# A change to a kernel

A Trainium2 kernel in Tile. Each change is traced through the code before it is run; then its result is given, and at the end why.

## The inputs

From the reference program:

~~~python
D_MODEL = 1024
BATCH = 1
SEQ = 512
DEPTH = 1
DEC_BATCH = 8
DEC_SEQ = 1
PAST_LEN = 4096
PAGE_SIZE = 128
CONV_W = 4
D_RNN = 1280
RG_BLOCK = 128
RG_BLOCKS = D_RNN // RG_BLOCK
RG_C = 8.0
GDN_HEADS = 8
GDN_DK = 128
GDN_DV = 128
GDN_KW = GDN_HEADS * GDN_DK
GDN_VW = GDN_HEADS * GDN_DV
GDN_CONV_C = 2 * GDN_KW + GDN_VW
GDN_CHUNK = 64
MLA_HEADS = 8
Q_LORA = 384
KV_LORA = 256
QK_NOPE = 64
QK_ROPE = 32
V_HEAD = 128
MLA_VW = MLA_HEADS * V_HEAD
MLA_SCALE = (QK_NOPE + QK_ROPE) ** -0.5
ROPE_BASE = 10000.0
Q_BLOCK = 128
D_FF = ((8 * D_MODEL // 3 + 255) // 256) * 256
N_BRANCH = 3
IN_SIZES = (D_RNN, D_RNN, GDN_CONV_C, GDN_VW, GDN_HEADS, GDN_HEADS, Q_LORA, KV_LORA + QK_ROPE, N_BRANCH * D_MODEL)
N_IN = sum(IN_SIZES)
EPS = 1e-6
kernel_name = 'hybrid_rglru_gdn_mla_adaln_step'
~~~

The reference program's inputs, by name, type and shape:

~~~text
x_prompt: float32 [1, 512, 1024]
x_sample: float32 [8, 1, 1024]
cache_ckv: float32 [1, 320, 128, 256]
cache_krope: float32 [1, 320, 128, 32]
state_rg_conv: float32 [1, 8, 3, 1280]
state_rg_h: float32 [1, 8, 1280]
state_gdn_conv: float32 [1, 8, 3, 3072]
state_gdn_S: float32 [1, 8, 8, 128, 128]
page_table: int32 [8, 32]
c_prompt: float32 [1, 1024]
c_sample: float32 [8, 1024]
w_ada: float32 [1, 1024, 6144]
b_ada: float32 [1, 6144]
g_norm1: float32 [1, 1024]
g_norm2: float32 [1, 1024]
w_in: float32 [1, 1024, 10416]
rg_conv_w: float32 [1, 4, 1280]
rg_conv_b: float32 [1, 1280]
rg_wa: float32 [1, 10, 128, 128]
rg_ba: float32 [1, 1280]
rg_wx: float32 [1, 10, 128, 128]
rg_bx: float32 [1, 1280]
rg_lambda: float32 [1, 1280]
gdn_conv_w: float32 [1, 4, 3072]
gdn_A_log: float32 [1, 8]
gdn_dt_bias: float32 [1, 8]
gdn_norm_g: float32 [1, 128]
mla_q_norm_g: float32 [1, 384]
w_uq: float32 [1, 384, 768]
mla_kv_norm_g: float32 [1, 256]
w_ukv: float32 [1, 256, 1536]
w_rg_proj: float32 [1, 1280, 1024]
w_gdn_proj: float32 [1, 1024, 1024]
w_mla_proj: float32 [1, 1024, 1024]
w_o: float32 [1, 1024, 1024]
w_ffn_in: float32 [1, 1024, 5632]
w_ffn_out: float32 [1, 2816, 1024]
g_final: float32 [1024]
~~~

## The kernel

This version passes the check below. Parts that the changes do not touch are left out, as marked.

~~~python
from contextlib import ExitStack, nullcontext
from itertools import chain, islice, product
import numpy as np
import concourse.bass as bass
import concourse.tile as tile
from concourse import mybir
F32 = mybir.dt.float32
F32R = mybir.dt.float32r
BF16 = mybir.dt.bfloat16
I32 = mybir.dt.int32
AF = mybir.ActivationFunctionType
ALU = mybir.AluOpType
# ... lines 13 to 19 left out
NT = 2 * HB
CW = 544
EPS = 1e-6
H = 8
SCALE = float(96 ** -0.5)
# ... lines 25 to 29 left out
for _name, _w in (("gn1", 8), ("gn2", 8), ("gf", 8), ("bada", 48), ("rgw", 40), ("rgb", 10), ("rba", 10),
                  ("rbx", 10), ("lam", 10), ("gw", 96), ("alog", 8), ("dtb", 8), ("gng", 1), ("qng", 3),
                  ("kng", 2), ("h0", 80), ("cT", 72)):
    _PRM[_name] = (_n, _w)
    _n += _w
NPRM = _n
_CST = {}
_n = 0
for _name, _w in (("ident", 128), ("ones", 128), ("neg", 128), ("css", 2),
                  ("eps", 4), ("eye8", 64), ("selkr", 128), ("sele", 128), ("selo", 128), ("mj", 4),
                  ("s9", 9), ("h16", 2), ("rep", 128), ("nlo", 2), ("s8", 8)):
# ... lines 41 to 48 stand in the diff
VBUF = 5
DL = 8
GL = 5
FILL = (4, 4, 3, 1, 3)
def view2(t):
    return t.rearrange("p (a b) -> p a b", a=2)
def pr(t):
    return view2(t)[:, :, 0:256]
def sm(t):
# ... lines 58 to 64 left out
def build(tc, I, O):
    with ExitStack() as es:
        emit(es, tc, I, O)
def emit(es, tc, I, O):
    nc = tc.nc
    V, A, G, TE, SP = nc.vector, nc.scalar, nc.gpsimd, nc.tensor, nc.sync
    def pool(name, **kw):
        return tc.tile_pool(name=name, bufs=1, reuse_waits="tile", **kw)
    cp = es.enter_context(tc.tile_pool(name="cst", bufs=1))
    wp = es.enter_context(tc.tile_pool(name="wp", bufs=2))
    dr = es.enter_context(tc.tile_pool(name="dr", bufs=1, space=DRAM))
    cst = cp.tile([128, NCST], F32, name="cst")
    prm = cp.tile([128, NPRM], F32, name="prm")
    SP.dma_start(prm, I["prm"])
    def C(n):
        a, w = _CST[n]
        return cst[:, a:a + w]
    def Pm(n):
        a, w = _PRM[n]
        return prm[:, a:a + w]
    ident, ones = C("ident"), C("ones")
    e1 = C("eps")[:, 0:1]
    e2 = C("eps")[:, 1:2]
    zero1 = C("eps")[:, 3:4]
# ... lines 89 to 94 left out
    def s_tile(tag="s"):
        return bank.get(tag, bank["pool"]).tile([128, 512], F32, tag=tag, name=tag, bufs=bank["bufs"][tag])
    def P2(t):
        return t[:, :, 0:HB]
    queue = [SP]
    def load(src, n, p=wp, bufs=2):
        raw = p.tile([128, 1024], F32, tag="raw", name="raw", bufs=bufs)
        queue[0].dma_start(raw[:, :n], src)
        return raw
    def split(raw, n, p=wp, bufs=2):
        hi = p.tile([128, 1024], F32R, tag="whi", name="whi", bufs=bufs)
        lo = p.tile([128, 1024], F32R, tag="wlo", name="wlo", bufs=bufs)
        A.activation(hi[:, :n], raw[:, :n], AF.Copy)
# ... lines 108 to 111 left out
    def gemm(pt, ws, xs, nk, k0=0, start=True, stop=True, halves=((0, 1),), ks=None):
# ... lines 113 to 119 left out
    def hilo(p, src, tag, bufs=None):
# ... lines 121 to 123 left out
        A.activation(hi, src, AF.Copy)
        V.tensor_tensor(lo, src, hi, ALU.subtract)
        return hi, lo
    mod = cp.tile([128, 48, 9], F32, name="mod")
    sc = cp.tile([128, 8, 32], F32, name="sc")
    ab1 = cp.tile([128, 8, 9], F32, name="ab1")
    ab2 = cp.tile([128, 8, 9], F32, name="ab2")
    cT = Pm("cT").rearrange("p (k n) -> p k n", k=8)
    G.memset(sc, 0.0)
    A.activation(ab1, cT, AF.Tanh, scale=0.5)
    V.scalar_tensor_tensor(sc[:, :, 0:9], ab1, 1.0, cT, ALU.add, ALU.mult)
    V.tensor_scalar(sc[:, :, 0:9], sc[:, :, 0:9], 0.5, None, ALU.mult)
    def ada_a(i, p, bufs):
        wa = [p.tile([128, 1024], F32, tag="wa", name="wa", bufs=bufs) for _ in range(2)]
        for r in range(2):
            SP.dma_start(wa[r], I["w_ada"][i, r])
        pt = s_tile()
        for r in range(2):
            w = wa[r].rearrange("p (t n) -> p t n", t=4)
            for j in range(4):
                TE.matmul(pt[32 * j:32 * j + 32, 0:256], sc[:, 4 * r + j, :], w[:, j, :], start=r == 0, stop=r == 1)
        md = p.tile([128, 256], F32, tag="md", name="md", bufs=2)
        A.activation(md, pt[:, 0:256], AF.Copy)
        return md
    def ada_b(i, md):
        p2 = s_tile()
# ... lines 150 to 157 stand in the diff
        for i, c in enumerate((0, 128, 132)):
            TE.matmul(pt[:, i:i + 1], ss[:, o + c:o + c + 128], ones[:, 0:1], start=True, stop=True)
        r = p.tile([128, 2, 3], F32, tag="r3", name="r3", bufs=2)
        A.activation(r[:, 0], pt[:, 0:3], AF.Sqrt, scale=1.0 / n, bias=e1)
        V.reciprocal(r[:, 1], r[:, 0])
        for i, (c, w) in enumerate(((0, 128), (128, 128), (256, 4))):
            TE.matmul(rs[:, c:c + w], r[:, 1, i:i + 1].to_broadcast([128, 128]), ident[:, 128 - w:128],
                      start=True, stop=True)
        return rs[:, 0:HB]
    def sum_squares(p, tiles, tag, bufs, w=NT):
# ... lines 168 to 175 left out
    def rstd(p, n, ss, tag, bufs, w=NT, tiles=None):
        rs = p.tile([128, w], F32, tag=tag, name="rs", bufs=bufs)[:, 0:NT]
        for a in range(2):
            A.activation(rs[:, a * HB:(a + 1) * HB], rstd_half(ss, n, a, p, tiles and tiles()), AF.Copy)
        return rs
    def modulate(p, xt, rs, ab, sh, hi, lo, k):
# ... lines 182 to 184 left out
        A.activation(pr(hf), pr(xn), AF.Identity, scale=ab[:, k, 0:1], bias=sh[:, k, 0:1])
# ... lines 186 to 188 left out
        A.activation(hi, hf, AF.Copy)
# ... lines 190 to 192 left out
    Qst = cp.tile([96, 3, 8, 32], F32, name="Qst")
# ... lines 194 to 197 left out
    V.tensor_scalar(gng, Pm("gng"), 0.5, None, ALU.mult)
    osf = cp.tile([128, 8, 8], F32, name="osf")
    omS = cp.tile([128, 8, 8], F32, name="omS")
    G.memset(Qst, 0.0)
    d_cq = dr.tile([3, 128, NT], F32, name="d_cq")
# ... lines 203 to 207 left out
    with ExitStack() as pha:
# ... lines 209 to 211 left out
        with ExitStack() as sub:
# ... lines 213 to 215 left out
            for k in range(8):
                SP.dma_start(xt[k], I["xT"][k])
            SP.dma_start(cst, I["cst"])
# ... lines 219 to 223 left out
            for k in range(8 + 2):
                if k < 8:
                    mds[k] = ada_a(k, p0, 12)
                if 1 <= k < 9:
                    ada_b(k - 1, mds.pop(k - 1))
# ... lines 229 to 268 left out
        with ExitStack() as sub:
            pa = sub.enter_context(pool("pa"))
            psum(sub, "psa", mm=2, s=2, c=2)
            def tg_tile(name):
                return pa.tile([128, CW], F32, tag="tg", name=name, bufs=4)
            def cw_tile(name):
                return pa.tile([128, CW], F32, tag="cw", name=name, bufs=6)
# ... lines 276 to 297 left out
            SP.dma_start(ct[64:128, 0:NT], I["csk"])
            pt = win_gemm(0)
            kr = tg_tile("kr")
            A.activation(view2(kr[:, 0:NT])[0:64], P2(pt)[0:64], AF.Copy)
            V.tensor_tensor(view2(kr[:, 0:NT])[64:128], P2(pt)[64:128], view2(ct[:, 0:NT])[64:128], ALU.mult)
            ab = pa.tile([64, 8], F32, name="ab")
            V.tensor_copy(ab.rearrange("p (a b) -> p a b", a=2), sm(kr[:, 0:NT])[0:64])
            pt = s_tile()
            for c in range(4):
                TE.transpose(pt[:, c * 64:(c + 1) * 64], kr[0:64, off(c):off(c) + 128], ident[0:64, 0:64])
            TE.transpose(pt[0:8, 256:320], ab, ident[0:64, 0:64])
            ptv = pt[:, 0:320].rearrange("p (c u h) -> p c u h", c=5, u=2)[:, :, :, 0:8]
            sx = pa.tile([128, 4, 50], F32, name="sx")
            bx = pa.tile([128, 5, 8], F32, name="bx")
            G.memset(sx[:, 3], 0.0)
            G.memset(bx[:, 4], 0.0)
            x5 = sx[:, 3, 0:40].rearrange("p (c h) -> p c h", c=5)
            dtb = Pm("dtb").unsqueeze(1)
            V.tensor_tensor(x5[:, 0:4], ptv[:, 0:4, 0], dtb.to_broadcast([128, 4, 8]), ALU.add)
            V.tensor_tensor(x5[0:8, 4], ptv[0:8, 4, 0], Pm("dtb")[0:8], ALU.add)
            A.activation(bx[:, 0:4], ptv[:, 0:4, 1], AF.Tanh, scale=0.5)
            A.activation(bx[0:8, 4], ptv[0:8, 4, 1], AF.Tanh, scale=0.5)
            V.tensor_scalar(gb[:, :, 1], bx[:, 0:4], 0.5, 0.5, ALU.mult, ALU.add)
            V.tensor_scalar(egS[:, 1], bx[0:8, 4], -0.5, -0.5, ALU.mult, ALU.add)
            V.tensor_scalar(sx[:, 3, 40:50], Pm("lam"), -1.0, None, ALU.mult)
            sp = softplus(sx[:, 3], [sx[:, i] for i in range(3)])
            V.tensor_scalar(lc[:, 0], sp[:, 40:50], -4.0, None, ALU.mult)
            V.tensor_scalar(lc[:, 1], sp[:, 40:50], 2.0, None, ALU.mult)
            nea = pa.tile([128, 8], F32, name="nea")
            A.activation(nea, Pm("alog"), AF.Exp)
            gx = sx[:, 0, 0:40].rearrange("p (c h) -> p c h", c=5)
            V.scalar_tensor_tensor(gx, sp[:, 0:40].rearrange("p (c h) -> p c h", c=5), -1.0,
                                   nea.unsqueeze(1).to_broadcast([128, 5, 8]), ALU.mult, ALU.mult)
            A.activation(egS[:, 0], gx[0:8, 4], AF.Exp)
            tri = pa.tile([128, 128], F32, tag="jk", name="tri", bufs=2)
            V.tensor_scalar(tri, C("neg"), -1.0, None, ALU.is_ge)
            pt = s_tile()
# ... lines 335 to 338 left out
            pt = s_tile()
            for c in range(4):
                TE.transpose(pt[0:8, c * 128:(c + 1) * 128], gb[:, c, 0, :], ident)
            A.activation(R, pt[0:8, :], AF.Copy)
            d_R = dr.tile([8, 512], F32, name="d_R")
            SP.dma_start(d_R, R)
            def rotary_key():
                pk = mm_tile()
                for a in range(2):
                    TE.matmul(pk[:, a, 0:HB], C("selkr")[64:128, :], kr[64:128, a * HB:(a + 1) * HB], start=True, stop=True)
                kf = tg_tile("kf")[:, 0:NT]
                A.activation(view2(kf), P2(pk), AF.Copy)
                SP.dma_start(O["krope"], kf[0:32, :])
                SP.dma_start(d_kr.rearrange("p (a b) -> p a b", a=2), pr(kf))
                V.tensor_copy(kns[64:96, 2].rearrange("p (a b) -> p a b", a=2), sm(kf)[64:96])
            def latent(lo, n, gname, dst, small, out):
                um = []
                for i in range(n):
                    pt = win_gemm(lo + i)
                    u = cw_tile("um")[:, 0:NT]
                    A.activation(view2(u), P2(pt), AF.Copy)
                    um.append(u)
                rs = rstd(pa, 128 * n, sum_squares(pa, um, "tg", 4, CW), "tg", 4, CW)
                for i in range(n):
                    V.scalar_tensor_tensor(um[i], um[i], Pm(gname)[:, i:i + 1], rs, ALU.mult, ALU.mult)
                    SP.dma_start(dst[i], um[i])
                    if out is not None:
# ... lines 366 to 399 stand in the diff
                                     d_ck.rearrange("c p n -> (c p) n")[96 * t:96 * t + n, a * HB + 256:a * HB + 260])
            gst = pa.tile([128, 24, 35], F32, name="gst")
            nbg = pa.tile([128, 24, 27], F32, name="nbg")
            SP.dma_start(gst, I["st_gdn"])
            def b4(t):
                return t.rearrange("p (c i) -> p c i", c=4)
            gw = Pm("gw").rearrange("p (n j) -> p n j", j=4)
            def rsqrt4(x, name):
                y = pa.tile([128, 2, 4], F32, tag="rsq", name=name, bufs=4)
# ... lines 409 to 411 left out
                for _ in range(4):
# ... lines 413 to 416 left out
            def g_tile(tag, bufs):
                return pa.tile([128, 512], F32, tag=tag, name=tag, bufs=bufs)
            def sm_tile(tag, n, bufs):
                return pa.tile([128, n], F32, tag=tag, name=tag, bufs=bufs)
            def prepare(p):
                hs, qkv = [], []
                Np = pa.tile([128, 8, 128], F32, tag="Np", name="Np", bufs=2)
                for u in range(2):
                    hd = 2 * p + u
                    qk = pa.tile([128, 2, CW], F32, tag="qk", name="qk", bufs=4)
                    vf = pa.tile([128, CW], F32, tag="vf", name="vf", bufs=2)
                    pg = g_tile("pg", 2)
                    SP.dma_start(pg, d_R[hd:hd + 1].to_broadcast([128, 512]))
                    qkv.append((qk, vf, pg))
                    for w in (1, 2, 0):
                        n = 3 * hd + w
                        pt = win_gemm(6 + n)
                        y = conv(pa, pt, gst[:, n], gw[:, n], zero1, nbg[:, n], cw_tile("cy"))
                        th = cw_tile("th")
                        A.activation(th, y, AF.Tanh, scale=0.5)
                        dst = vf if w == 2 else qk[:, w]
                        V.scalar_tensor_tensor(dst, th, 1.0, y, ALU.add, ALU.mult)
                        G.tensor_copy(G3[:, w, hd, :], dst[:, 0:32:4])
                for u, (qk, vf, pg) in enumerate(qkv):
                    hd = 2 * p + u
                    E = g_tile("E", 1)
                    for c in range(4):
                        V.scalar_tensor_tensor(E[:, c * 128:(c + 1) * 128], pg[:, c * 128:(c + 1) * 128],
                                               gb[:, c, 0, hd:hd + 1], C("neg"), ALU.subtract, ALU.add)
                    A.activation(E, E, AF.Exp)
                    gl = pa.tile([128, 2, 4], F32, tag="gl", name="gl", bufs=4)
                    V.tensor_copy(gl[:, 0], pg[:, 127:512:128])
                    V.tensor_tensor(gl[:, 1], gl[:, 0], gb[:, :, 0, hd], ALU.subtract)
                    A.activation(gl, gl, AF.Exp)
                    st = pa.tile([128, 4, 4], F32, tag="st", name="st", bufs=4)
                    jk = sm_tile("jk", 128, 2)
                    pq = s_tile()
                    for c in range(4):
                        TE.transpose(pq[:, c * 128:(c + 1) * 128], qk[:, 0, 32 + c * 128:160 + c * 128], ident)
                    for c in range(4):
                        A.activation(jk, pq[:, c * 128:(c + 1) * 128], AF.Square, accum_out=st[:, 0, c:c + 1])
                    ptk, ptv = s_tile(), s_tile()
                    for c in range(4):
                        TE.transpose(ptk[:, c * 128:(c + 1) * 128], qk[:, 1, 32 + c * 128:160 + c * 128], ident)
                    for c in range(4):
                        TE.transpose(ptv[:, c * 128:(c + 1) * 128], vf[:, 32 + c * 128:160 + c * 128], ident)
# ... lines 463 to 468 left out
                    V.tensor_tensor(st[:, 3], st[:, 3], gb[:, :, 1, hd], ALU.mult)
                    kdec, vs, At = g_tile("kdec", 4), g_tile("vs", 4), g_tile("At", 4)
                    V.tensor_tensor(b4(kdec), b4(ptk), gl[:, 1].unsqueeze(2).to_broadcast([128, 4, 128]), ALU.mult)
# ... lines 472 to 493 left out
            def c_tile(tag, n):
                return pa.tile([128, 8, n], F32, tag=tag, name=tag, bufs=1)
# ... lines 496 to 522 left out
            def double(p, N, Z6):
# ... lines 524 to 532 left out
                pb = s_tile("c")
# ... lines 534 to 550 left out
                for q in (0, 64):
                    a, b = slice(q, q + 32), slice(q + 32, q + 64)
                    pb = s_tile("c")
# ... lines 554 to 564 left out
                a, b = slice(0, 64), slice(64, 128)
                B2 = pa.tile([128, 8, 64], F32, tag="B2", name="B2", bufs=1)
                pb = s_tile("c")
                for c in range(8):
                    TE.matmul(pb[b, c * 64:(c + 1) * 64], N[a, c, b], Y64[:, c], start=True, stop=True)
                A.activation(B2[b], pb[b, 0:512].rearrange("p (c j) -> p c j", c=8), AF.Copy)
                pz = s_tile("c")
# ... lines 572 to 575 left out
            def chunks(p, Z, hs):
                S, os_ = [None, None], [g_tile("o", 2) for _ in range(2)]
                for c in range(4):
                    sl = slice(c * 128, (c + 1) * 128)
                    fl = slice(32 + c * 128, 160 + c * 128)
                    pu = [s_tile("c") for _ in range(2)]
# ... lines 582 to 588 left out
                    for u in range(2):
                        TE.matmul(pu[u][:, 128:256], Z[:, 4 * u + c], rhs[u], start=True, stop=True)
                        x = sm_tile("U", 128, 3)
                        V.tensor_scalar(x, pu[u][:, 128:256], hs[u][1][:, 3, c:c + 1], None, ALU.mult)
                        U.append(x)
                    for u in range(2):
# ... lines 595 to 600 left out
                        Sn.append(x)
                    for u in range(2):
                        po = s_tile()
                        if c:
                            TE.matmul(po[:, 0:128], hs[u][0][:, 0, fl], S[u], start=True, stop=True)
                            x = sm_tile("os", 128, 2)
                            A.activation(x, po[:, 0:128], AF.Copy, scale=eg[:, 0, c, 2 * p + u:2 * p + u + 1])
                        TE.matmul(po[:, 128:256], hs[u][5][:, sl], U[u], start=True, stop=True)
                        if c:
                            V.tensor_tensor(os_[u][:, sl], x, po[:, 128:256], ALU.add)
                        else:
                            A.activation(os_[u][:, sl], po[:, 128:256], AF.Copy)
                    S = Sn
                for u in range(2):
                    o, st = os_[u], hs[u][1]
                    SP.dma_start(O["gS_p"][:, 2 * p + u, :], S[u])
                    sr = pa.tile([128, 4], F32, tag="sr", name="sr", bufs=2)
# ... lines 618 to 623 left out
                    for c in range(4):
                        A.activation(o[:, c * 128:(c + 1) * 128], o[:, c * 128:(c + 1) * 128], AF.Copy, scale=ro[:, c:c + 1])
                return os_
            def zgate(hd, o):
                pt = win_gemm(30 + hd)
                tz = tg_tile("tz")[:, 0:NT]
                A.activation(view2(tz), P2(pt), AF.Tanh, scale=0.5)
                V.scalar_tensor_tensor(view2(tz), view2(tz), 1.0, P2(pt), ALU.add, ALU.mult)
                G.tensor_copy(zz_s[:, hd, :].rearrange("p (a b) -> p a b", a=2), sm(tz))
                pt = s_tile()
                for c in range(4):
                    TE.transpose(pt[:, c * 128:(c + 1) * 128], o[:, c * 128:(c + 1) * 128], ident)
                V.scalar_tensor_tensor(pr(tz), view2(pt), gng, pr(tz), ALU.mult, ALU.mult)
                SP.dma_start(d_og[hd].rearrange("p (a b) -> p a b", a=2), pr(tz))
# ... lines 638 to 644 stand in the diff
            fill(FILL[4])
            for p in range(4):
                Z = double(p, Np, Z6)
                os_ = chunks(p, Z, hs)
                if p < 3:
                    Np, hs = prepare(p + 1)
                    Z6 = diagonal(p + 1, Np)
# ... lines 652 to 658 stand in the diff
                    sample_queries(cqs)
                fill(FILL[p])
            SP.dma_start(O["gconv"], nbg)
        def lru_steps(p):
            def tg_tile(name):
                return p.tile([128, CW], F32, tag="tg", name=name, bufs=4)
            def cw_tile(name):
                return p.tile([128, CW], F32, tag="cw", name=name, bufs=6)
            rst = p.tile([128, 10, 35], F32, name="rst")
            nbr = p.tile([128, 10, 27], F32, name="nbr")
            A.dma_start(rst, I["st_rg"])
            hout = p.tile([128, 10, 9], F32, name="hout")
            rw4 = Pm("rgw").rearrange("p (n j) -> p n j", j=4)
            hb = p.tile([128, 2, 10], F32, name="hb")
            V.tensor_scalar(hb[:, 0], Pm("rba"), 0.5, None, ALU.mult)
            V.tensor_scalar(hb[:, 1], Pm("rbx"), 0.5, None, ALU.mult)
            h0 = Pm("h0").rearrange("p (n s) -> p n s", n=10)
            lru_x, lru_h = {}, {}
            def lru_a(n):
                pt = win_gemm(38 + n)
                xc = conv(p, pt, rst[:, n], rw4[:, n], Pm("rgb")[:, n:n + 1], nbr[:, n],
                          p.tile([128, CW], F32, tag="xc", name="xc", bufs=2))
                rgr = p.tile([128, 256], F32, tag="rgr", name="rgr", bufs=1)
                SP.dma_start(rgr, I["w_rg2"][n])
                lru_x[n] = xc, hilo(p, rgr, "rgw", bufs=1), hilo(p, xc, "xc", bufs=2)
            def lru_b(n):
                xc, (wh, wl), (xh, xl) = lru_x.pop(n)
                tt = []
                for w in range(2):
                    sl = slice(w * 128, w * 128 + 128)
                    t_ = cw_tile(f"t{w}")
                    for a in range(2):
                        ca = slice(a * 272, (a + 1) * 272)
                        pw = s_tile()
                        for i, (a_, b_) in enumerate(((wh, xh), (wh, xl), (wl, xh))):
                            TE.matmul(pw[:, 0:272], a_[:, sl], b_[:, ca], start=i == 0, stop=i == 2)
                        A.activation(t_[:, ca], pw[:, 0:272], AF.Tanh, scale=0.5, bias=hb[:, w, n:n + 1])
                    tt.append(t_)
                tr, ti = tt
                ex, th = cw_tile("ex"), cw_tile("th")
# ... lines 699 to 707 left out
                V.tensor_tensor_scan(hs[:, 32:CW], th[:, 32:CW], ti[:, 32:CW], 0.0, ALU.mult, ALU.add)
# ... lines 709 to 711 left out
                G.tensor_copy(hout[:, n, 0:1], hs[:, CW - 1:CW])
                lru_h[n] = hs
            def lru_c(n):
# ... lines 715 to 724 left out
                SP.dma_start(d_ro[n], ge)
            lru_a(0)
            yield
            for n in range(10):
                if n < 9:
                    lru_a(n + 1)
                    yield
# ... lines 732 to 736 left out
        def delta_samples(pz):
# ... lines 738 to 765 left out
            for t in range(2):
# ... lines 767 to 776 left out
                for j in range(4):
                    hd = 4 * t + j
# ... lines 779 to 783 left out
                for j in range(4):
                    hd = 4 * t + j
# ... lines 786 to 814 left out
                for a in range(2):
# ... lines 816 to 818 left out
                    for j in range(4):
                        hd = 4 * t + j
# ... lines 821 to 843 left out
        pb = smp.enter_context(pool("pb", side="right"))
        pss = smp.enter_context(tc.tile_pool(name="pss", bufs=1, space=PSUM, side="right", reuse_waits="tile"))
        def a_tile(tag):
            return pss.tile([128, 512], F32, tag=tag, name=tag)
# ... lines 848 to 860 left out
        def sample_part(g, part, st, opt):
            SC = pb.tile([128, 1024], F32, tag="SC", name="SC", bufs=2)
            mx = pb.tile([128, 8], F32, tag="mx", name="mx", bufs=2)
            for blk in range(4):
# ... lines 865 to 878 left out
                po = a_tile("sp")
                for t in range(3):
                    for j in range(4):
                        TE.matmul(po[32 * j:32 * j + 32, 0:256], Qst[:, t, 4 * g + j, :], cts[j][:, :, t, :],
                                  start=t == 0, stop=t == 2)
                V.reduce_max(mx[:, blk:blk + 1], po[:, 0:256], axis=AX.X)
                A.activation(SC[:, blk * 256:(blk + 1) * 256], po[:, 0:256], AF.Copy)
                yield
# ... lines 887 to 890 left out
            pa = a_tile("sa")
            for tg in range(4):
                if tg % 2 == 0:
                    vts = []
                    for j in range(4):
                        vt = pb.tile([128, 1024], F32, tag="cv", name="cv", bufs=VBUF)
                        G.indirect_dma_start(vt, None, I["ckv2"], bass.IndirectOffsetOnAxis(
                            ap=vix[:, (4 * g + j) * 4 + part, tg // 2:tg // 2 + 1], axis=0))
                        vts.append(vt)
                ptp = a_tile("sp")
                for t in range(2):
                    TE.transpose(ptp[:, t * 128:(t + 1) * 128], SCv[:, tg * 2 + t], ident)
                PTt = pb.tile([128, 256], F32, tag="PT", name="PT", bufs=2)
                A.activation(PTt, ptp[:, 0:256], AF.Copy)
                for t in range(2):
                    o = (tg % 2 * 2 + t) * 256
                    for j in range(4):
                        TE.matmul(pa[32 * j:32 * j + 32, 0:256], PTt[:, t * 128 + 32 * j:t * 128 + 32 * j + 32],
                                  vts[j][:, o:o + 256], start=tg == 0 and t == 0, stop=tg == 3 and t == 1)
                if tg < 3:
                    yield
            A.activation(opt[:, part], pa[:, 0:256], AF.Copy)
            yield
        def sample_group(g):
            st = pb.tile([128, 4, 8], F32, tag="stt", name="st", bufs=2)
            opt = pb.tile([128, 5, 256], F32, tag="opt", name="opt")
            for part in range(4):
                yield from sample_part(g, part, st, opt)
            uv = [pb.tile([128, 1024], F32, tag="cv", name="uv", bufs=VBUF) for _ in range(2)]
            for c in range(2):
                SP.dma_start(uv[c], I["w_uv"][c])
            pn = a_tile("sa")
            for t in range(3):
                for j in range(4):
                    TE.matmul(pn[32 * j:32 * j + 32, 0:4], Qst[:, t, 4 * g + j, :], kns[:, t, 4 * g:4 * g + 4],
                              start=t == 0, stop=t == 2)
            n4 = pb.tile([128, 4], F32, tag="n4", name="n4", bufs=2)
            V.tensor_tensor(n4, pn[:, 0:4], C("mj"), ALU.mult)
            V.reduce_sum(st[:, 0, 4:5], n4, axis=AX.X)
            G.memset(st[:, 1, 4:5], 1.0)
            pbk = a_tile("sp")
            cb = pb.tile([128, 2, 128], F32, tag="PT", name="cb", bufs=2)
            for c in range(2):
                V.tensor_copy(cb[:, c].rearrange("p (j n) -> p j n", j=4),
                              ckv_s[:, c, 4 * g:4 * g + 4].unsqueeze(2).to_broadcast([128, 4, 32]))
                TE.matmul(pbk[:, c * 128:(c + 1) * 128], cb[:, c], ident, start=True, stop=True)
            A.activation(opt[:, 4], pbk[:, 0:256], AF.Copy)
# ... lines 938 to 942 left out
            V.reciprocal(st[:, 3, 3:4], st[:, 3, 2:3])
            V.tensor_scalar(st[:, 2, 0:5], st[:, 2, 0:5], st[:, 3, 3:4], None, ALU.mult)
            ol = opt[:, 0]
            V.tensor_scalar(ol, ol, st[:, 2, 0:1], None, ALU.mult)
            for i in range(1, 5):
                V.scalar_tensor_tensor(ol, opt[:, i], st[:, 2, i:i + 1], ol, ALU.mult, ALU.add)
            yield
            pt = a_tile("sp")
# ... lines 951 to 965 stand in the diff
            due[0] += n
            for _ in islice(samples, int(due[0])):
                pass
            due[0] -= int(due[0])
        with ExitStack() as sub:
            psum(sub, "psz", mm=2, s=2)
            pz = sub.enter_context(pool("pz"))
            dl = delta_samples(pz)
            for i, _ in enumerate(lru_steps(pz)):
                if i >= DL:
                    for _ in islice(dl, 1):
                        pass
                steps(STEPS[3])
                if i % GL == GL - 1:
                    for d in islice(gates, 1):
                        gate(d, pz.tile([128, CW], F32, tag="tg", name="gt", bufs=4)[:, 0:NT])
            for _ in dl:
                pass
            for d in gates:
                gate(d, pz.tile([128, CW], F32, tag="tg", name="gt", bufs=4)[:, 0:NT])
                steps(STEPS[0])
    d_om = dr.tile([8, 128, 512], F32, name="d_om")
    with ExitStack() as sub:
# ... lines 989 to 992 left out
        def values(lat):
            uvs = [wload(I["w_uv"][c], 1024) for c in range(2)]
            for b in range(4):
# ... lines 996 to 1002 left out
                A.activation(view2(vv[:, b]), pt, AF.Copy)
# ... lines 1004 to 1013 left out
        with ExitStack() as sub2:
            pl = sub2.enter_context(pool("pl"))
            psum(sub2, "psl", mm=2, s=1)
            csq = pl.tile([128, 2, 512], F32, name="csq")
            krp = pl.tile([128, 512], F32, name="krp")
            lat = {}
            for nm, src, n in (("ck", d_ck, 2), ("cq", d_cq, 3)):
                for i in range(n):
                    f = pl.tile([128, NT], F32, tag="bf", name="bf", bufs=2)
                    SP.dma_start(f, src[i])
                    lat[nm, i] = hilo(pl, f, f"{nm}{i}", bufs=1)
            SP.dma_start(csq, I["csq"])
            SP.dma_start(krp, d_kr)
            V.tensor_copy(mbf[:, 0], ident)
            pt = s_tile()
            TE.transpose(pt[:, 0:128], C("neg"), ident)
            V.tensor_copy(mbf[:, 1], pt[:, 0:128])
            values(lat)
            for p in range(4):
                pt = lat_gemm(lat, wload(I["w_uk"][p], 256), 0, "ck", 2)
                kt = ph.tile([128, 2, 512], F32, name=f"kt{p}")
                for u in range(2):
                    lo_, hi_ = slice(64 * u, 64 * u + 64), slice(64 - 64 * u, 128 - 64 * u)
                    A.activation(view2(kt[lo_, u]), pt[lo_, :, 0:256], AF.Copy)
# ... lines 1038 to 1046 left out
        pp = sub.enter_context(pool("pp"))
# ... lines 1048 to 1064 left out
        def attend(p, b, Ps, po):
            n = 128 * (b + 1)
            for u in range(2):
                hd = 2 * p + u
                pT = s_tile("h")
                for kb in range(b + 1):
                    TE.transpose(pT[:, kb * 128:(kb + 1) * 128], Ps[u][:, kb * 128:(kb + 1) * 128], ident)
                PTt = pp.tile([128, 512], F32, tag="PTm", name="PTm", bufs=3)
                A.activation(PTt[:, 0:n], pT[:, 0:n], AF.Copy)
                for kb in range(b + 1):
                    TE.matmul(po[u][:, b * 128:n], vv[:, kb, hd * 128:(hd + 1) * 128], PTt[:, kb * 128:(kb + 1) * 128],
# ... lines 1076 to 1078 left out
        for i, (p, b) in enumerate(order):
            if b == 0:
                po = [s_tile("ho") for _ in range(2)]
            nxt = scores(*order[i + 1]) if i < 15 else None
            attend(p, b, Ps, po)
            Ps = nxt
            steps(STEPS[1])
            if b == 3:
                for u in range(2):
                    om = pp.tile([128, 512], F32, tag="om", name="om", bufs=2)
                    V.tensor_copy(om, po[u])
                    SP.dma_start(d_om[2 * p + u], om)
# ... lines 1091 to 1093 left out
    with ExitStack() as sub:
        pg = sub.enter_context(pool("pg"))
        def fetch(src, n, samples):
            xh, xl = [], []
            for k in range(n):
# ... lines 1099 to 1101 left out
                else:
                    queue[0].dma_start(pr(f), src[k].rearrange("p (a b) -> p a b", a=2))
                    G.tensor_copy(sm(f), samples[:, k, :].rearrange("p (a b) -> p a b", a=2))
                a_, b_ = hilo(pg, f, "br", bufs=18)
                xh.append(a_)
                xl.append(b_)
            return xh, xl
        def merge(xs, nk, w, gate0, first, then=None):
            for d in range(8):
# ... lines 1111 to 1113 left out
                pp = mm_tile()
                n0 = nk if nk <= 8 else nk // 2
                for k0 in range(0, nk, n0):
                    ws = wload(I[w][d, :, k0 * 128:(k0 + n0) * 128], n0 * 128)
                    gemm(pp, ws, xs, n0, k0=k0, start=k0 == 0, stop=k0 + n0 == nk)
                if first:
                    V.scalar_tensor_tensor(view2(macc[d]), view2(tg), 1.0, P2(pp), ALU.add, ALU.mult)
                else:
                    V.scalar_tensor_tensor(view2(tg), view2(tg), 1.0, P2(pp), ALU.add, ALU.mult)
# ... lines 1123 to 1126 left out
        merge(fetch(d_og, 8, osf), 8, "w_gdn", 8, False)
        steps(99)
        smp.close()
        queue[0] = SP
        pw = es.enter_context(pool("pw", side="right"))
        pw_sub = ExitStack()
        wm = pw_sub.enter_context(pool("wm", side="right"))
        mhl = []
        psw = es.enter_context(tc.tile_pool(name="psw", bufs=1, space=PSUM, side="right", reuse_waits="tile"))
# ... lines 1136 to 1147 stand in the diff
    x1 = [x1a[:, k] for k in range(8)]
    for k in range(2):
        A.dma_start(x1[k], I["xT"][k])
    gt = fp.tile([128, 2, 8, 9], F32, name="gt")
    ss = fp.tile([128, NT], F32, name="ss")
    sqt = fp.tile([128, 4], F32, name="sqt")
    def residual(d, i, pt, a=None, square=True):
        if d == 0:
            V.tensor_scalar(gt[:, i], mod[:, 16 + 24 * i:24 + 24 * i], 0.5, None, ALU.mult)
        sl = slice(0, 2) if a is None else slice(a, a + 1)
# ... lines 1158 to 1165 left out
                A.activation(sqt[:, 0:1], ss[:, 0:1], AF.Sqrt)
            if d:
                V.tensor_tensor(view2(ss)[:, sl], view2(ss)[:, sl], view2(sq)[:, sl], ALU.add)
    h2h = [fp.tile([128, NT], F32R, name=f"h2h{k}") for k in range(8)]
    h2l = [fp.tile([128, NT], F32R, name=f"h2l{k}") for k in range(8)]
    with pool("wo") as wo:
        mh, ml = zip(*mhl)
        for d in range(7):
            if d < 6:
# ... lines 1175 to 1189 stand in the diff
                                   Pm("gn2")[:, k:k + 1].to_broadcast([128, 9]), ALU.add, ALU.mult)
            modulate(wo, x1[k], rs, ab2, mod[:, 24:32], h2h[k], h2l[k], k)
    pw_sub.close()
    with pool("f2") as f2:
        for half in range(2):
            fh, fl = [], []
            for f in range(11):
                n = half * 11 + f
                ada(1)
                pg = mm_tile()
                gemm(pg, wload(I["w_f1"][n], 1024), (h2h, h2l), 8)
                pu = mm_tile()
                gemm(pu, wload(I["w_f1"][22 + n], 1024), (h2h, h2l), 8)
# ... lines 1203 to 1207 left out
                fh.append(a_)
                fl.append(b_)
            for d in range(8):
                ws = [(wload(I["w_f2"][d, :, (half * 11 + k0) * 128:(half * 11 + k0 + nk) * 128], nk * 128), k0, nk)
                      for k0, nk in ((0, 6), (6, 5))]
                if half == 0 or d < 7:
# ... lines 1214 to 1217 left out
                    if half:
                        A.activation(x1[d], x1[d], AF.Copy, scale=Pm("gf")[:, d:d + 1])
                    continue
                rs = []
                for a in range(2):
                    sl = slice(a * HB, (a + 1) * HB)
# ... lines 1224 to 1227 left out
                    A.activation(x1[7][:, sl], x1[7][:, sl], AF.Copy, scale=Pm("gf")[:, 7:8])
                    rf = f2.tile([128, HB], F32, tag="rf", name="rf", bufs=2)
                    A.activation(rf, rstd_half(ss, D, a, f2), AF.Copy)
                    rs.append(rf)
                for a in range(2):
                    sl = slice(a * HB, (a + 1) * HB)
                    for k in range(8):
                        e = G if k in (1, 4, 6) else V
                        e.tensor_tensor(x1[k][:, sl], x1[k][:, sl], rs[a], ALU.mult)
                        if k % 2:
                            SP.dma_start(O["y"][k - 1:k + 1, :, sl].rearrange("k p n -> p k n"), x1a[:, k - 1:k + 1, sl])
# ... lines 1239 to 1243 left out
def tiles(W, cols):
    K = W.shape[0]
    return W[:, cols].reshape(K // 128, 128, len(cols)).transpose(1, 0, 2).reshape(128, -1)
def consts():
    c = np.zeros((128, NCST), np.float32)
    def put(n, v):
        a, w = _CST[n]
        c[:, a:a + w] = np.asarray(v).reshape(128, w)
    p = np.arange(128)[:, None]
    q = np.arange(128)[None, :]
    put("ident", p == q)
# ... lines 1255 to 1257 left out
    css = np.full((128, 2), SCALE, np.float32)
    css[64:128, 0] = np.concatenate([cos, sin])[:, 0] * np.float32(SCALE)
    css[0:64, 1] = css[64:128, 0]
    put("css", css)
    put("eps", np.tile(np.array([EPS, 4 * EPS, 512 * EPS * EPS, 0.0]), (128, 1)))
    put("eye8", np.tile(np.eye(8).reshape(1, 64), (128, 1)))
# ... lines 1264 to 1266 left out
    put("sele", s)
    put("selo", np.roll(s, 64, 0))
# ... lines 1269 to 1281 left out
def prep(x):
    x = {k: np.asarray(v) for k, v in x.items()}
    r = {}
    r["xT"] = h260(x["x_prompt"][0], x["x_sample"][:, 0]).T.reshape(8, 128, NT)
    prm = np.zeros((128, NPRM), np.float32)
    def put(n, v):
        a, w = _PRM[n]
        v = np.asarray(v)
        prm[:v.shape[0], a:a + w] = v.reshape(v.shape[0], w)
    def fm(v, n):
        return v.reshape(n, 128).T
# ... lines 1293 to 1295 left out
    put("bada", fm(x["b_ada"][0], 48))
    put("rgw", x["rg_conv_w"][0].reshape(4, 10, 128).transpose(2, 1, 0))
    for a, b in (("rgb", "rg_conv_b"), ("rba", "rg_ba"), ("rbx", "rg_bx"), ("lam", "rg_lambda")):
        put(a, fm(x[b][0], 10))
    put("gw", x["gdn_conv_w"][0].reshape(4, 3, 8, 128).transpose(3, 2, 1, 0))
    put("alog", np.tile(x["gdn_A_log"], (128, 1)))
    put("dtb", np.tile(x["gdn_dt_bias"], (128, 1)))
    put("gng", x["gdn_norm_g"][0][:, None])
    put("qng", fm(x["mla_q_norm_g"][0], 3))
    put("kng", fm(x["mla_kv_norm_g"][0], 2))
    put("h0", x["state_rg_h"][0].reshape(8, 10, 128).transpose(2, 1, 0))
    put("cT", np.concatenate([x["c_prompt"], x["c_sample"]]).reshape(9, 8, 128).transpose(2, 1, 0))
    r["prm"] = prm
    r["cst"] = consts()
# ... lines 1310 to 1315 stand in the diff
    tabs = np.repeat(np.concatenate([coss, sins]), 8, 1)
    r["csk"] = h260(tab.T, tabs.T).T
    csq = np.full((2, 128, 512), SCALE, np.float32)
    csq[0, 64:128] = tab * np.float32(SCALE)
    csq[1, 0:64] = tab * np.float32(SCALE)
    r["csq"] = csq.transpose(1, 0, 2).reshape(128, 1024)
    W = x["w_in"][0]
    Wz = np.concatenate([W, np.zeros((D, 1), np.float32)], 1)
    zc = W.shape[1]
# ... lines 1325 to 1328 left out
    def rng(a, n):
        for i in range(n):
            ch.append(tiles(W, a + i * 128 + np.arange(128)))
    rng(O_MQ, 3)
    rng(O_MKV, 2)
    for hd in range(8):
        for w in range(3):
            rng(O_QKV + w * 1024 + hd * 128, 1)
# ... lines 1337 to 1341 left out
    U = x["w_uq"][0]
    uq = []
    for hd in range(8):
        nope = hd * 96 + np.arange(64)
        ro = hd * 96 + 64 + np.arange(32)
        cols = [nope, ro, np.roll(ro, -16)] if hd % 2 == 0 else [ro, np.roll(ro, -16), nope]
        uq.append(tiles(U, np.concatenate(cols)))
    r["w_uq"] = np.stack([np.concatenate(uq[2 * i:2 * i + 2], 1) for i in range(4)])
    UK = x["w_ukv"][0].reshape(256, 8, 192)
    uk, uv = UK[:, :, :64], UK[:, :, 64:]
    r["w_ukT"] = uk.transpose(1, 2, 0).reshape(4, 128, 256).transpose(1, 0, 2).reshape(128, 1024)
    r["w_uk"] = np.stack([tiles(uk.reshape(256, 512), i * 128 + np.arange(128)) for i in range(4)])
    r["w_uv"] = uv.reshape(2, 128, 1024)
    sg = x["state_gdn_conv"][0].reshape(8, 3, 3, 8, 128).transpose(4, 3, 2, 0, 1).reshape(128, 24, 8, 3)
    for n, (nc_, src) in {"st_gdn": (24, sg),
                          "st_rg": (10, x["state_rg_conv"][0].reshape(8, 3, 10, 128).transpose(3, 2, 0, 1))}.items():
# ... lines 1358 to 1361 left out
    r["S0"] = x["state_gdn_S"][0].reshape(2, 4, 8, 128, 128).transpose(2, 0, 3, 1, 4).reshape(8, 2, 128, 512)
# ... lines 1363 to 1373 left out
    r["ckvT"] = kk.reshape(NPOOL, 128, 3, 96).transpose(0, 3, 2, 1).reshape(NPOOL * 96, 384)
    r["ckv2"] = ck.reshape(NPOOL * 32, 1024)
    pt = x["page_table"].astype(np.int32)
    r["pt"] = pt.reshape(1, 256)
    r["ptk"] = np.tile(pt.reshape(1, 256), (128, 1))
    r["ptv"] = np.repeat(pt.reshape(8, 4, 8).transpose(2, 0, 1).reshape(8, 32), 16, 0)
# ... lines 1380 to 1402 left out
def kernel(**inputs):
# ... lines 1404 to 1407 left out
    I = {n: nc.dram_tensor(f"in_{n}", a.shape, mybir.dt.from_np(a.dtype), kind="ExternalInput").ap()
# ... lines 1409 to 1414 left out
~~~

## The check

Each version is built for the chip and then run in the instruction-level simulator with its race detector on. The run must end, and the outputs must be finite and agree with the reference within bounds. A version can fail by a data race, a semaphore race, a deadlock, NaN or inf, wrong values, a read of memory that it has not written, or a refusal by the build. The simulator fills memory that was never written with NaN and refuses most reads of bytes that still belong to an earlier tile. Tile gives a tile its slot at its first write; tiles of one tag take their slots in the order in which the code first writes them, while other ready work may be reordered; a deadlock over slots is found when the kernel is built.

## Change 1, to the kernel above

~~~diff
--- before.py
+++ after.py
@@ -41,8 +41,7 @@
     _CST[_name] = (_n, _w)
     _n += _w
 NCST = _n
-ADA = ([(k, 8 + k) for k in range(8)] + [(k, k + 1) for k in range(16, 24, 2)] +
-       [(24 + k, 32 + k) for k in range(8)] + [(k, k + 1) for k in range(40, 48, 2)])
+ADA = [(k, 8 + k) for k in range(8)]
 EARLY = 3
 STEPS = (1, 1, 2, 1)
 POOLED = (1, 3, 5)
@@ -150,8 +149,27 @@
         for u, n in enumerate(ADA[i]):
             TE.matmul(p2[:, u * 16:u * 16 + 9], md[:, u * 128:(u + 1) * 128], C("s9"), start=True, stop=True)
             V.tensor_scalar(mod[:, n, :], p2[:, u * 16:u * 16 + 9], Pm("bada")[:, n:n + 1], None, ALU.add)
-    def ada_block(i, p, bufs):
-        ada_b(i, ada_a(i, p, bufs))
+    def ada_steps(p, bufs):
+        for b in range(4):
+            pt = s_tile()
+            for k in range(8):
+                wa = p.tile([128, 1024], F32, tag="wa", name="wa", bufs=bufs)
+                SP.dma_start(wa, I["w_ada2"][b, k])
+                for j in range(4):
+                    TE.matmul(pt[32 * j:32 * j + 32, 0:256], sc[:, k, :], wa[:, j * 256:(j + 1) * 256],
+                              start=k == 0, stop=k == 7)
+                yield
+            md = p.tile([128, 256], F32, tag="md", name="md", bufs=2)
+            A.activation(md, pt[:, 0:256], AF.Copy)
+            p2 = s_tile()
+            for u in range(2):
+                TE.transpose(p2[:, u * 128:(u + 1) * 128], md[:, u * 128:(u + 1) * 128], ident)
+            n = slice(16 + 8 * b, 24 + 8 * b)
+            V.tensor_tensor(mod[:, n].rearrange("p (j u) s -> p u j s", u=2),
+                            p2[:, 0:256].rearrange("p (u j s) -> p u j s", u=2, j=4)[:, :, :, 0:9],
+                            Pm("bada")[:, n].rearrange("p (j u) -> p u j", u=2).unsqueeze(3).to_broadcast([128, 2, 4, 9]),
+                            ALU.add)
+            yield
     def rstd_half(ss, n, a, p, tiles=None):
         o = a * HB
         pt, rs = tiles or (s_tile(), s_tile())
@@ -366,34 +384,41 @@
                         SP.dma_start(out[i], um[i])
                     V.tensor_copy(small[:, i, :].rearrange("p (a b) -> p a b", a=2), sm(um[i]))
             def sample_queries(cqs):
-                pq = s_tile()
+                rws = []
                 for pp in range(4):
                     rw = pa.tile([128, 2, CW], F32, tag="qk", name="rw", bufs=4).rearrange("p a b -> p (a b)")
                     SP.dma_start(rw[:, 0:768], I["w_uq"][pp])
-                    for u in range(2):
-                        hd = 2 * pp + u
-                        for k in range(3):
-                            TE.matmul(pq[:, hd * 8:hd * 8 + 8], rw[:, (u * 3 + k) * 128:(u * 3 + k + 1) * 128],
-                                      cqs[:, k, :], start=k == 0, stop=k == 2)
-                qs = pa.tile([128, 8, 8], F32, name="qs")
-                pqv = pq[:, 0:64].rearrange("p (h s) -> p h s", h=8)
+                    rws.append(rw[:, 0:768].rearrange("p (u k n) -> p u k n", u=2, k=3))
+                pq = s_tile()
+                for k in range(3):
+                    for pp in range(4):
+                        TE.matmul(pq[32 * pp:32 * pp + 32, 0:256], cqs[:, k, :], rws[pp][:, :, k, :], start=k == 0, stop=k == 2)
+                x = cw_tile("x")[:, 0:256]
+                A.activation(x, pq[:, 0:256], AF.Copy)
+                pt = s_tile()
                 for u in range(2):
-                    V.tensor_scalar(qs[:, u:8:2, :], pqv[:, u:8:2, :], C("css")[:, u:u + 1], None, ALU.mult)
+                    TE.transpose(pt[:, u * 128:(u + 1) * 128], x[:, u * 128:(u + 1) * 128], ident)
+                ptv = pt[:, 0:256].rearrange("p (u h s) -> p u h s", u=2, h=4)
+                for u in range(2):
+                    V.tensor_scalar(qs[:, u:8:2, 0:8], ptv[:, u, :, 0:8], C("css")[:, u:u + 1], None, ALU.mult)
                 rw = pa.tile([128, 2, CW], F32, tag="qk", name="rw", bufs=4).rearrange("p a b -> p (a b)")
                 SP.dma_start(rw[:, 0:1024], I["w_ukT"])
                 for u in range(2):
+                    pq = s_tile()
+                    for q in range(4):
+                        TE.matmul(pq[32 * q:32 * q + 32, 0:256], qs[64 * u:64 * u + 64, 2 * q + u, :],
+                                  rw[64 * u:64 * u + 64, q * 256:(q + 1) * 256], start=True, stop=True)
+                    x = cw_tile("x")[:, 0:256]
+                    A.activation(x, pq[:, 0:256], AF.Copy)
                     pl = s_tile()
-                    for q in range(4):
-                        for t in range(3):
-                            n = 96 if t < 2 else 64
-                            o = (t * 4 + q) * 8
-                            TE.matmul(pl[0:n, o:o + 8], rw[64 * u:64 * u + 64, q * 256 + t * 96:q * 256 + t * 96 + n],
-                                      qs[64 * u:64 * u + 64, 2 * q + u, :], start=True, stop=True)
-                    TE.matmul(pl[64:96, 128:160], C("selo" if u else "sele")[:, 64:96], qs[:, u:8:2, :], start=True, stop=True)
-                    plv = pl[:, 0:96].rearrange("p (t h s) -> p t s h", t=3, h=4)
+                    for t in range(3):
+                        n = 96 if t < 2 else 64
+                        TE.transpose(pl[0:n, t * 128:(t + 1) * 128], x[:, t * 96:t * 96 + n], ident)
+                    TE.matmul(pl[64:96, 384:416], C("selo" if u else "sele")[:, 64:96], qs[:, u:8:2, 0:8], start=True, stop=True)
+                    plv = pl[:, 0:384].rearrange("p (t h s) -> p t s h", t=3, h=4)[:, :, 0:8]
                     V.tensor_copy(Qst[:, 0:2, :, u:8:2], plv[0:96, 0:2])
                     V.tensor_copy(Qst[0:64, 2, :, u:8:2], plv[0:64, 2])
-                    V.tensor_copy(Qst[64:96, 2, :, u:8:2], pl[64:96, 128:160].rearrange("p (h s) -> p s h", h=4))
+                    V.tensor_copy(Qst[64:96, 2, :, u:8:2], pl[64:96, 384:416].rearrange("p (h s) -> p s h", h=4))
                 for t, n in ((0, 96), (1, 96), (2, 64)):
                     for a in range(2):
                         SP.dma_start(kns[0:n, t, 4 * a:4 * a + 4],
@@ -638,7 +663,10 @@
             def fill(n):
                 for d in islice(gates, n):
                     gate(d, tg_tile("gt")[:, 0:NT])
-            cqs = pa.tile([128, 3, 8], F32, name="cqs")
+            cqs = pa.tile([128, 3, 32], F32, name="cqs")
+            qs = pa.tile([128, 8, 32], F32, name="qs")
+            G.memset(cqs, 0.0)
+            G.memset(qs, 0.0)
             Np, hs = prepare(0)
             rotary_key()
             Z6 = diagonal(0, Np)
@@ -652,7 +680,7 @@
                 for u in range(2):
                     zgate(2 * p + u, os_[u])
                 if p == 0:
-                    latent(1, 3, "qng", d_cq, cqs, None)
+                    latent(1, 3, "qng", d_cq, cqs[:, :, 0:8], None)
                 if p == 1:
                     latent(4, 2, "kng", d_ck, ckv_s, O["ckv"])
                 if p == 2:
@@ -951,15 +979,23 @@
             for c in range(2):
                 TE.transpose(pt[:, c * 128:(c + 1) * 128], ol[:, c * 128:(c + 1) * 128], ident)
             olT = pb.tile([128, 256], F32, tag="PT", name="olT", bufs=2)
-            V.tensor_copy(olT, pt[:, 0:256])
+            V.tensor_copy(olT[:, 0:64].rearrange("p (c j h) -> p c j h", c=2, j=4),
+                          pt[:, 0:256].rearrange("p (c j h) -> p c j h", c=2, j=4)[:, :, :, 0:8])
             yield
             po = a_tile("sa")
-            olv = olT.rearrange("p (c j h) -> p c j h", c=2, j=4)
-            for hd in range(8):
-                for c in range(2):
-                    TE.matmul(po[:, hd * 4:hd * 4 + 4], uv[c][:, hd * 128:(hd + 1) * 128], olv[:, c, :, hd],
+            for c in range(2):
+                for i in range(4):
+                    TE.matmul(po[32 * i:32 * i + 32, 0:256], olT[:, c * 32:(c + 1) * 32], uv[c][:, i * 256:(i + 1) * 256],
                               start=c == 0, stop=c == 1)
-            V.tensor_copy(omS[:, :, 4 * g:4 * g + 4], po[:, 0:32].rearrange("p (h j) -> p h j", h=8))
+            of = pb.tile([128, 256], F32, tag="PT", name="of", bufs=2)
+            A.activation(of, po[:, 0:256], AF.Copy)
+            yield
+            pt = a_tile("sp")
+            for q in range(2):
+                TE.transpose(pt[:, q * 128:(q + 1) * 128], of[:, q * 128:(q + 1) * 128], ident)
+            for q in range(2):
+                V.tensor_copy(omS.rearrange("p (i q) s -> p i q s", q=2)[:, :, q, 4 * g:4 * g + 4],
+                              pt[:, q * 129:q * 129 + 136].rearrange("p (i x) -> p i x", i=4)[:, :, 0:32:8])
         samples = chain(sample_group(0), sample_group(1))
         due = [0]
         def steps(n):
@@ -1136,12 +1172,12 @@
         bank["s"] = psw
         bank["bufs"]["s"] = 2
         def ada(n):
-            for i in islice(adas, n):
-                ada_block(i, pw, 6)
-        adas = iter(range(8, 24))
+            for _ in islice(adas, n):
+                pass
+        adas = ada_steps(pw, 6)
         def then(d):
             mhl.append(hilo(wm, macc[d], "ma", bufs=8))
-            ada(d % 2)
+            ada(1 + d % 2)
         merge(fetch(d_om, 8, omS), 8, "w_mla", 16, False, then)
     fp = es.enter_context(pool("ff"))
     x1a = fp.tile([128, 8, NT], F32, name="x1")
@@ -1175,15 +1211,15 @@
                 A.dma_start(x1[d + 2], I["xT"][d + 2])
             pt = mm_tile()
             gemm(pt, wload(I["w_o"][d], 1024), (mh, ml), 8)
-            ada(1)
+            ada(2)
             residual(d, 0, pt)
+        ada(1)
         ws = wload(I["w_o"][7], 1024)
         rs = wo.tile([128, NT], F32, name="rs")
         for a in range(2):
             pt = mm_tile()
             gemm(pt, ws, (mh, ml), 8, halves=((a,),))
             residual(7, 0, pt, a)
-            ada(a)
             A.activation(rs[:, a * HB:(a + 1) * HB], rstd_half(ss, D, a, wo), AF.Copy)
         for k in range(8):
             V.scalar_tensor_tensor(ab2[:, k], mod[:, 32 + k], 1.0,
@@ -1310,6 +1346,7 @@
     wa = x["w_ada"][0]
     r["w_ada"] = np.stack([wa.reshape(2, 4, 128, 48, 128)[:, :, :, list(n)].transpose(0, 2, 1, 3, 4).reshape(2, 128, 1024)
                            for n in ADA])
+    r["w_ada2"] = wa[:, 2048:].reshape(8, 128, 4, 1024).transpose(2, 0, 1, 3)
     _, cos, sin = rope(np.arange(512))
     _, coss, sins = rope(np.array([4096.0]))
     tab = np.concatenate([cos, sin])
~~~

### Trace

1. Inventory, in diff order.
   - `ADA` shrinks to 8 pairs, used by the early loop.
   - `ada_block` becomes the generator `ada_steps`: tags "wa" and "md", PSUM tag "s", new input `w_ada2`, `mod[16:48]`.
   - `sample_queries`: four `rw` tiles (tag "qk", bufs 4) in a list, `x` tiles (tag "cw"), `s_tile` banks, `qs` and `Qst`.
   - `cqs` and `qs` become 32 wide and zeroed; `latent` gets `cqs[:, :, 0:8]`.
   - The group tail gets `olT`, `of` (tag "PT") and `a_tile` "sa"/"sp", and writes `omS`.
   - `ada(n)` now advances steps: `1 + d % 2` in `then`, 2 per `w_o` trip, and one before the last.
   - `prep` adds `w_ada2`.

2. `ada_steps` data. `wa[:, 2048:]` is 1024 x 4096; reshaped and transposed, `w_ada2[b, k]` holds rows 128k.. and columns 2048 + 1024b.. as [128, 1024]. The matmul puts column j*256 + u*128 + p at `pt[32j+s, u*128+p]`. All 128 rows are written, since `sc` has 32 columns and `G.memset(sc, 0.0)` zeroes the spare ones. After the transpose, `p2[p, u*128+32j+s]` belongs to n = 16+8b+2j+u, which is `"p (j u) s -> p u j s"`. The operands are [128,2,4,9], three free dimensions; the Trainium skill describes the tensor-tensor layout as three 3-D patterns, with partitions taken separately. One input is in PSUM. Values agree.

3. Do the steps come in time? A block is 8 + 1 = 9 yields, so 36 in all. The merge calls 1,2,1,2,1,2,1,2 = 12; block 0 (`mod[16:24]`) is finished before `residual(0, 0, ...)` reads it. The seven `w_o` trips add 14, giving 26, and `ada(1)` makes 27 = 3 x 9. Blocks 1 and 2 are then complete before `mod[:, 32 + k]` and `mod[:, 24:32]` are read. The 22 calls in `f2` cover the last nine in f = 0..8 of half 0, before the second residual reads `mod[40:48]`.

4. Can the `pt` held across yields starve tag "s", which has 2 slots? At 27 the generator rests after a block's last yield, holding no accumulating bank when `rstd_half` asks for two. Within a block, `pt` and `p2` use two. The printed merge and `f2` lines ask only for `mm_tile`. No starvation is shown.

5. `sample_queries` arithmetic. `pq[32pp+s, u*128+n]` sums over k; its four quadrants each get `start=k == 0`, and a clear reaches only the written quadrants. The transpose gives `(u h s)` with s = 32, and `qs[:, u:8:2, 0:8]` takes head 2h+u. The second product is `pq[32q+s, 0:256]`, transposed by 96-column pieces into `pl[0:n, t*128:]`. The `selo`/`sele` product goes to 384:416, away from them. `plv` maps q to heads `u:8:2`. The zero memsets cover the spare columns of `cqs` and `qs`.

6. Slots of "qk" are the next question. The tag has 4. `prepare` takes two per call through `qk = pa.tile(..., tag="qk", bufs=4)`. In trip p = 2 the order is `chunks(2)`, `prepare(3)`, `zgate`, then `sample_queries`. At that point the two tiles of `prepare(3)` are live: `chunks(3)` will read `hs[u][0][:, 0, fl]` for c = 1, 2, 3, and that [128, 2, CW] indexing is the `qk` layout. The two tiles of `prepare(2)` are free after `chunks(2)`. So two slots are available.

7. Formerly each `rw` was consumed by its own six matmuls before the next was needed, so two slots could rotate. Now four `rw` are loaded, and the loop is `for k in range(3): for pp in range(4)`. `rws[0]` and `rws[1]` take the two free slots. `rws[2]` needs a third.

8. Who could give it? `rws[0]` is released only after its k = 2 matmul. In the order of the code, (k=0,pp=0) and (k=0,pp=1) run, then (k=0,pp=2) needs `rws[2]`, and (k=1,pp=0) and (k=2,pp=0) come after that. All write the one bank `pq`. Tile tracks a PSUM tensor by bank and gives two TensorE instructions on it queue order; with that order, (k=1,pp=0) stays behind (k=0,pp=2). `rws[0]` then cannot be released before `rws[2]` is loaded, nor `rws[1]`.

9. Could `chunks(3)` run early and free a `prepare(3)` slot? Its read of `hs[u][0]` writes `po = s_tile()`. Tag "s" tiles are first written in code order, and ahead of that `po` stand the `pt`, `pq` and `pl` tiles of `sample_queries`. That `pt` transposes `x`, a copy of the finished `pq`, which needs `rws[2]` and `rws[3]`. The circle closes: `rws[2]` waits for a slot, the slot for `chunks(3)`, `chunks(3)` for tag "s", tag "s" for `pq`, `pq` for `rws[2]`.

10. One escape remains: if the scheduler keyed order by exact quadrant rather than bank, the three pp = 0 matmuls could be pulled forward and release `rws[0]`. The bank-level tracking speaks against it, but the scheduler's code is not printed.

11. Group tail. `olT` column c*32+8j+h is written for all 64 columns read. `po[32i+8j+h, x]` holds head 2i + x//128. After the transposes, the wanted column is q*128+32i+8j+2i+q = 129q+34i+8j; the view's 34-wide rows with step 8 give exactly that, at most 129+102+24 = 255, inside the 256 written. "PT" has two slots for `olT` and `of`, which suffices. The extra yield does no harm: `steps(99)` would run whatever is left of `samples`.

12. Weighing. The arithmetic and the ada schedule hold. The one fault found is the four simultaneously held `rw` tiles with two "qk" slots occupied until `chunks(3)`; it would be met when the kernel is built, before any value is computed. The forecast is a slot deadlock, with the reordering of step 10 as the remaining way through.

Verdict before the run: it deadlocks (chance of passing: 27 in 100).

### Result

The version deadlocked.

~~~text
DeadlockException: Deadlock detected!
Tile rw_5741 (needed by I-5742, InstDMACopy from kernel.py::390) is waiting for a slot of tag 'qk' of pool 'pa' (bufs=4); all of that tag's slots are held by qk_4956, qk_5173, rw_5737, rw_5739.
Tile U_6165 (needed by I-6166, InstTensorScalarPtr from kernel.py::617) is waiting for a slot of tag 'U' (without tag= or offset=, a tile's tag is its name) of pool 'pa' (bufs=3); all of that tag's slots are held by U_6136, U_6139, U_6162.
Tile whi_6882 (needed by I-6884, InstActivation from kernel.py::106) is waiting for a slot of tag 'whi' (without tag= or offset=, a tile's tag is its name) of pool 'wp' (bufs=2); all of that tag's slots are held by whi_6531, whi_6690.
Tile raw_7213 (needed by I-7214, InstDMACopy from kernel.py::101) is waiting for a slot of tag 'raw' (without tag= or offset=, a tile's tag is its name) of pool 'wp' (bufs=2); all of that tag's slots are held by raw_6880, raw_7021.
If the tiles on a line above must be live at the same time, raise bufs= for their tag or give some of them another tag.
  line 1448, in kernel: with tile.TileContext(nc) as tc:
~~~

## Trying a fix

Steps 6 to 9 found this. qk_4956 and qk_5173 are the live pair of prepare(3), rw_5737 and rw_5739 are rws[0] and rws[1], and rw_5741 is rws[2], wanting a fifth slot of 4. The U, whi and raw lines are later waits.

~~~diff
--- before.py
+++ after.py
@@ -385,13 +385,11 @@
                     V.tensor_copy(small[:, i, :].rearrange("p (a b) -> p a b", a=2), sm(um[i]))
             def sample_queries(cqs):
-                rws = []
+                pq = s_tile()
                 for pp in range(4):
                     rw = pa.tile([128, 2, CW], F32, tag="qk", name="rw", bufs=4).rearrange("p a b -> p (a b)")
                     SP.dma_start(rw[:, 0:768], I["w_uq"][pp])
-                    rws.append(rw[:, 0:768].rearrange("p (u k n) -> p u k n", u=2, k=3))
-                pq = s_tile()
-                for k in range(3):
-                    for pp in range(4):
-                        TE.matmul(pq[32 * pp:32 * pp + 32, 0:256], cqs[:, k, :], rws[pp][:, :, k, :], start=k == 0, stop=k == 2)
+                    rv = rw[:, 0:768].rearrange("p (u k n) -> p u k n", u=2, k=3)
+                    for k in range(3):
+                        TE.matmul(pq[32 * pp:32 * pp + 32, 0:256], cqs[:, k, :], rv[:, :, k, :], start=k == 0, stop=k == 2)
                 x = cw_tile("x")[:, 0:256]
                 A.activation(x, pq[:, 0:256], AF.Copy)
~~~

With pp outside k, the three matmuls of one rw stand together, so its slot frees before the third load needs one; two rotating slots serve all four and w_ukT. Each quadrant of pq still opens with its own start, which clears only that quadrant, and sums the same products in the same k order. No tile or byte is added. The remaining risk is a fault in the new layouts or in left-out lines that the deadlock hid. Chance of passing: 88 in 100.

The patched version passed the check.

The run confirms that placing all the matmuls of one `rw` ahead of the next load in the code clears the deadlock, and that the outputs agree; the patched version was not run on a chip. It does not show how the U, whi and raw waits hung on the first. The patch cures the fault for the check and keeps the change's layout. It gives up the k-outer order, in which four quadrants in turn used one `cqs[:, k, :]`.

## Why change 1 failed

The rule is from the code and the message: tiles of one tag that must be live together have to fit the slots of that tag that are free at that call or can come free without waiting for one of these tiles. Before the change, each `rw` was used up by its own six matmuls before the next load in the order of the code, so two slots could rotate.

On a chip. The build stops while the instructions are being ordered, so no program exists and nothing reaches a chip.

The trace in hindsight. The forecast was right. Steps 6 to 8 decided it: two slots kept for later reads, two `rw` held, the third with no slot. Step 9 gives the ring that keeps the `qk` tiles held; the message lists the other stuck tiles without naming the "s" tag, so that link stays likely.

Step 10's doubt is settled: no pulling forward of the pp = 0 matmuls released `rws[0]`. It rested on the unprinted scheduler.

Step 4 is false in part: "The printed merge and `f2` lines ask only for `mm_tile`" misses `rstd_half(ss, D, a, f2)`, which takes two `s_tile()`; by then the 36 steps are used up (27 + 9 by f = 8), so its conclusion holds.

To carry over. When a loop that loads and uses up one tile at a time becomes a list of tiles held across an outer loop, count the slots of the tag that are free at that call: its `bufs` less the tiles that other code keeps for later reads.
